# A change to a kernel

A Trainium2 kernel in Tile. Each change is traced through the code before it is run; then its result is given, and at the end why.

## The reference

~~~python
import numpy as np
def setup_inputs():
    B, H, S = (2, 8, 2112)
    max_rel = 16
    return {'logits': np.random.randn(B, H, S, S).astype(np.float32), 'rel_bias': np.random.randn(H, 2 * max_rel + 1).astype(np.float32)}
def reference(logits, rel_bias):
    B, H, S, _ = logits.shape
    max_rel = 16
    pos = np.arange(S)
    rel = pos[:, None] - pos[None, :]
    rel_clipped = np.clip(rel, -max_rel, max_rel) + max_rel
    bias = rel_bias[:, rel_clipped].copy()
    logits = logits + bias[None, :, :, :]
    logits = logits - logits.max(axis=-1, keepdims=True)
    exp = np.exp(logits)
    return (exp / exp.sum(axis=-1, keepdims=True)).astype(np.float32)
import numpy as _np_drawn
_drawn = setup_inputs
def setup_inputs():
    _np_drawn.random.seed(92544728)
    return _drawn()
~~~

## The kernel

This version passes the check below.

~~~python
from contextlib import ExitStack
import concourse.bass as bass
import concourse.tile as tile
from concourse import bass_utils, mybir
from concourse._compat import with_exitstack
FP32 = mybir.dt.float32
I32 = mybir.dt.int32
ACTF = mybir.ActivationFunctionType
ALU = mybir.AluOpType
ENG = mybir.EngineType
@with_exitstack
def kernel_body(
    ctx: ExitStack,
    tc: tile.TileContext,
    logits: bass.AP,
    rel_bias: bass.AP,
    out: bass.AP,
):
    nc = tc.nc
    P = 128
    B, H, S, S2 = logits.shape
    assert S == S2
    MR = 16
    W = 2 * MR + 1
    RP = H * S // P
    NB = S // RP
    assert NB * RP == S and RP * P == H * S and P // NB == H
    FW = S + RP - 1
    BIG = 3.0e38
    NBUF = 4
    R = 6
    M = NBUF // B
    G = M * R
    K = RP // G
    assert K * G == RP
    SW = S + G - 1
    DV = 4
    io = ctx.enter_context(tc.tile_pool(name="io", bufs=1))
    X = [io.tile([P, R * S], FP32, tag=f"X{b}", name=f"X{b}") for b in range(NBUF)]
    F2 = io.tile([P, SW + 1], FP32, tag="F2", name="F2")
    pid = io.tile([P, 2], I32, tag="pid", name="pid")
    own = io.tile([P, W + 2 * NB + 1], FP32, tag="own", name="own")
    rbK, rest, reg = own[:, 0:W], own[:, W : W + NB], own[:, W + NB : W + 2 * NB + 1]
    nmax = io.tile([P, NBUF * R], FP32, tag="nmax", name="nmax")
    tot = io.tile([P, NBUF * R], FP32, tag="tot", name="tot")
    rec = io.tile([P, NBUF * R], FP32, tag="rec", name="rec")
    num = rec[:, 0 : NB + 1]
    ps = ctx.enter_context(tc.tile_pool(name="ps", bufs=1, space=bass.MemoryType.PSUM))
    F = ps.tile([P, 2560], FP32, tag="F", name="F")
    Z = ps.tile([P, 512], FP32, tag="Z", name="Z")
    zc = [0]
    def small(n):
        zc[0] += 16 * -(-n // 16)
        return Z[:, zc[0] - 16 * -(-n // 16) : zc[0] - 16 * -(-n // 16) + n]
    eq, lt = (small(NB) for _ in range(2))
    hsel = small(H)
    le, gt = (small(NB + 1) for _ in range(2))
    qh = small(2)
    def view(t, offset, dims):
        return bass.AP(tensor=t.tensor, offset=t.offset + offset, ap=[[list(t.ap[0])[0], P]] + dims)
    def rows(t, k, m):
        return bass.AP(
            tensor=t.tensor, offset=t.offset + (m // M) * (H * S * S) + (m % M) * R * S + k * (G * S), ap=[[RP * S, P], [1, R * S]],
        )
    with tc.tile_critical(no_gpsimd_drain=True):
        ld = [nc.alloc_semaphore(f"ld{b}") for b in range(NBUF)]
        st = [nc.alloc_semaphore(f"st{b}") for b in range(NBUF)]
        added = nc.alloc_semaphore("added")
        expd = nc.alloc_semaphore("expd")
        scaled = nc.alloc_semaphore("scaled")
        inv = nc.alloc_semaphore("inv")
        rb = nc.alloc_semaphore("rb")
        zero = nc.alloc_semaphore("zero")
        idx = nc.alloc_semaphore("idx")
        dve = nc.alloc_semaphore("dve")
        def take(eng, sem, n):
            eng.wait_ge(sem, n).then_inc(sem, -n)
        def load(k, m):
            nc.sync.dma_start(out=X[m][:, :], in_=rows(logits, k, m)).then_inc(ld[m], 16)
        def store(k, m):
            take(nc.scalar, scaled, R)
            nc.scalar.dma_start(out=rows(out, k, m), in_=X[m][:, :]).then_inc(st[m], 16)
        for m in range(NBUF):
            load(0, m)
        with nc.Fori(0, K - 1, 1, engines=[ENG.SP]) as k:
            for m in range(NBUF):
                take(nc.sync, st[m], 16)
                load(k + 1, m)
        for m in range(NBUF):
            take(nc.sync, st[m], 16)
        v = nc.vector
        done = [0]
        def then(ins):
            done[0] += 1
            ins.then_inc(dve, 1)
        def settle():
            take(v, dve, done[0])
            done[0] = 0
        Q = 32
        step = list(F2.ap[0])[0]
        T = F2[:, 0 : H * W]
        v.memset(T, 0.0).then_inc(zero, 1)
        nc.scalar.wait_ge(zero, 1)
        nc.scalar.dma_start(
            out=bass.AP(tensor=F2.tensor, offset=F2.offset, ap=[[Q * step, P // Q], [1, H * W]]),
            in_=bass.AP(tensor=rel_bias.tensor, offset=rel_bias.offset, ap=[[0, P // Q], [1, H * W]]),
        ).then_inc(rb, 16)
        nc.gpsimd.iota(pid[:, :], pattern=[[0, 2]], base=0, channel_multiplier=1).then_inc(idx, 1)
        nc.gpsimd.iota(
            num, pattern=[[1, NB + 1]], base=0, channel_multiplier=0,
            allow_small_or_imprecise_dtypes=True,
        ).then_inc(idx, 1)
        v.wait_ge(idx, 2)
        then(v.tensor_scalar(out=pid[:, 0:1], in0=pid[:, 0:1], scalar1=NB - 1, scalar2=None, op0=ALU.bitwise_and))
        then(v.tensor_scalar(out=pid[:, 1:2], in0=pid[:, 1:2], scalar1=4, scalar2=H - 1,
                             op0=ALU.logical_shift_right, op1=ALU.bitwise_and))
        settle()
        then(v.tensor_copy(out=qh, in_=pid[:, :]))
        settle()
        q, h = qh[:, 0:1], qh[:, 1:2]
        for o, n, s, op in ((eq, NB, q, ALU.is_equal), (lt, NB, q, ALU.is_lt), (hsel, H, h, ALU.is_equal),
                            (le, NB + 1, q, ALU.is_le), (gt, NB + 1, q, ALU.is_gt)):
            then(v.tensor_scalar(out=o, in0=num[:, 0:n], scalar1=s, scalar2=None, op0=op))
        v.wait_ge(rb, 16)
        then(v.stream_shuffle(out=T, in_=T, mask=[0] * Q))
        settle()
        heads = view(F2, H * W, [[W, H], [1, W]])
        then(v.tensor_tensor(out=heads, in0=view(F2, 0, [[W, H], [1, W]]), in1=view(hsel, 0, [[1, H], [0, W]]),
                             op=ALU.mult))
        settle()
        then(v.tensor_reduce(out=rbK, in_=view(F2, H * W, [[1, W], [W, H]]), axis=mybir.AxisListType.X, op=ALU.add))
        settle()
        low, high = rbK[:, W - 1 : W], rbK[:, 0:1]
        C0 = RP - 1 - MR
        bands = view(F, C0, [[RP, NB], [1, W]])
        then(v.tensor_scalar(out=rest, in0=lt, scalar1=low, scalar2=None, op0=ALU.mult))
        then(v.tensor_scalar(out=reg, in0=le, scalar1=low, scalar2=None, op0=ALU.mult))
        settle()
        then(v.scalar_tensor_tensor(out=rest, in0=gt[:, 0:NB], scalar=high, in1=rest, op0=ALU.mult, op1=ALU.add))
        then(v.scalar_tensor_tensor(out=reg, in0=gt, scalar=high, in1=reg, op0=ALU.mult, op1=ALU.add))
        then(v.tensor_tensor(out=bands, in0=view(eq, 0, [[1, NB], [0, W]]), in1=view(rbK, W - 1, [[0, NB], [-1, W]]),
                             op=ALU.mult))
        settle()
        then(v.tensor_tensor(out=bands, in0=bands, in1=view(rest, 0, [[1, NB], [0, W]]), op=ALU.add))
        then(v.tensor_copy(out=view(F, C0 + W, [[RP, NB - 1], [1, RP - W]]),
                           in_=view(reg, 1, [[1, NB - 1], [0, RP - W]])))
        then(v.tensor_copy(out=F[:, 0:C0], in_=reg[:, 0:1].to_broadcast([P, C0])))
        last = C0 + W + (NB - 1) * RP
        then(v.tensor_copy(out=F[:, last:FW], in_=reg[:, NB : NB + 1].to_broadcast([P, FW - last])))
        settle()
        def window(k):
            then(v.tensor_copy(out=F2[:, 0:SW], in_=F[:, bass.ds(RP - G - k * G, SW)]))
            settle()
        def row(m, i):
            return X[m][:, i * S : (i + 1) * S]
        def col(t, m, i, n=1):
            c = m * R + i
            return t[:, c : c + n]
        def add(m):
            take(v, ld[m], 16)
            for i in range(R):
                x = G - 1 - (m % M) * R - i
                v.tensor_tensor_reduce(
                    out=row(m, i), in0=row(m, i), in1=F2[:, x : x + S],
                    scale=-1.0, scalar=BIG, op0=ALU.add, op1=ALU.min, accum_out=col(nmax, m, i),
                ).then_inc(added, 1)
        def exps(m):
            for i in range(R):
                if i < R - 1:
                    nc.scalar.wait_ge(added, i + 1)
                else:
                    take(nc.scalar, added, R)
                nc.scalar.activation(
                    out=row(m, i), in_=row(m, i), func=ACTF.Exp, scale=-1.0, bias=col(nmax, m, i),
                    accum_out=col(tot, m, i),
                ).then_inc(expd, 1)
        def scales_begin(eng, m):
            if m < NBUF - 1:
                eng.wait_ge(inv, m + 1)
            else:
                take(eng, inv, NBUF)
        def scale(m):
            take(v, expd, R)
            v.reciprocal(out=col(rec, m, 0, R), in_=col(tot, m, 0, R)).then_inc(inv, 1 if m < NBUF - 1 else NBUF + 1)
            scales_begin(v, m)
            for i in range(DV):
                v.tensor_scalar_mul(out=row(m, i), in0=row(m, i), scalar1=col(rec, m, i)).then_inc(scaled, 1)
        def scale_rest(m):
            scales_begin(nc.scalar, m)
            for i in range(DV, R):
                nc.scalar.activation(
                    out=row(m, i), in_=row(m, i), func=ACTF.Copy, scale=col(rec, m, i),
                ).then_inc(scaled, 1)
        with nc.Fori(0, K, 1, engines=[ENG.DVE]) as k:
            window(k)
            for m in range(NBUF):
                add(m)
                scale(m)
        with nc.Fori(0, K, 1, engines=[ENG.Activation]) as k:
            for m in range(NBUF):
                exps(m)
                scale_rest(m)
                store(k, m)
_INS = ['logits', 'rel_bias']
_OUTS = [((2, 8, 2112, 2112), 'float32')]
def kernel(**inputs):
    import numpy as _np
    import concourse.bacc as _bacc
    import concourse.tile as _tile
    from concourse import mybir as _mybir
    from concourse.bass_utils import run_bass_kernel_spmd as _run
    nc = _bacc.Bacc("TRN2", target_bir_lowering=False, num_devices=1)
    arrays, args = {}, []
    for name in _INS:
        a = _np.ascontiguousarray(inputs[name])
        if a.dtype.kind in "iu":
            a = a.astype(_np.int64)
        arrays[f"in_{name}_dram"] = a
        args.append(nc.dram_tensor(f"in_{name}_dram", a.shape, _mybir.dt.from_np(a.dtype), kind="ExternalInput").ap())
    for i, (shape, dtype) in enumerate(_OUTS):
        dt = _mybir.dt.from_np(_np.dtype(dtype))
        args.append(nc.dram_tensor(f"out_{i}_dram", shape, dt, kind="ExternalOutput").ap())
    with _tile.TileContext(nc) as tc:
        kernel_body(tc, *args)
    r = _run(nc, [arrays], core_ids=[0])
    got = tuple(r.results[0][f"out_{i}_dram"] for i in range(len(_OUTS)))
    return got[0]
~~~

## The check

Each version is built for the chip and then run in the instruction-level simulator with its race detector on. The run must end, and the outputs must be finite and agree with the reference within bounds. A version can fail by a data race, a semaphore race, a deadlock, NaN or inf, wrong values, a read of memory that it has not written, or a refusal by the build. The simulator fills memory that was never written with NaN and refuses most reads of bytes that still belong to an earlier tile. Tile gives a tile its slot at its first write; tiles of one tag take their slots in the order in which the code first writes them, while other ready work may be reordered; a deadlock over slots is found when the kernel is built.

## Change 1, to the kernel above

~~~diff
--- before.py
+++ after.py
@@ -35,14 +35,16 @@
     assert K * G == RP
     SW = S + G - 1
     DV = 4
+    HOLD = 9
     io = ctx.enter_context(tc.tile_pool(name="io", bufs=1))
-    X = [io.tile([P, R * S], FP32, tag=f"X{b}", name=f"X{b}") for b in range(NBUF)]
+    XX = io.tile([P, NBUF * R * S], FP32, tag="X", name="X")
+    X = [XX[:, b * R * S : (b + 1) * R * S] for b in range(NBUF)]
     F2 = io.tile([P, SW + 1], FP32, tag="F2", name="F2")
     pid = io.tile([P, 2], I32, tag="pid", name="pid")
     own = io.tile([P, W + 2 * NB + 1], FP32, tag="own", name="own")
     rbK, rest, reg = own[:, 0:W], own[:, W : W + NB], own[:, W + NB : W + 2 * NB + 1]
-    nmax = io.tile([P, NBUF * R], FP32, tag="nmax", name="nmax")
-    tot = io.tile([P, NBUF * R], FP32, tag="tot", name="tot")
+    nmax = io.tile([P, M * R], FP32, tag="nmax", name="nmax")
+    tot = io.tile([P, M * R], FP32, tag="tot", name="tot")
     rec = io.tile([P, NBUF * R], FP32, tag="rec", name="rec")
     num = rec[:, 0 : NB + 1]
     ps = ctx.enter_context(tc.tile_pool(name="ps", bufs=1, space=bass.MemoryType.PSUM))
@@ -58,13 +60,16 @@
     qh = small(2)
     def view(t, offset, dims):
         return bass.AP(tensor=t.tensor, offset=t.offset + offset, ap=[[list(t.ap[0])[0], P]] + dims)
-    def rows(t, k, m):
+    def rows(t, k, b, c):
         return bass.AP(
-            tensor=t.tensor, offset=t.offset + (m // M) * (H * S * S) + (m % M) * R * S + k * (G * S), ap=[[RP * S, P], [1, R * S]],
+            tensor=t.tensor, offset=t.offset + b * (H * S * S) + c * (R * S) + k * (G * S),
+            ap=[[RP * S, P], [1, R * S]],
         )
     with tc.tile_critical(no_gpsimd_drain=True):
         ld = [nc.alloc_semaphore(f"ld{b}") for b in range(NBUF)]
-        st = [nc.alloc_semaphore(f"st{b}") for b in range(NBUF)]
+        st = [nc.alloc_semaphore(f"st{c}") for c in range(M)]
+        stored = nc.alloc_semaphore("stored")
+        landed = nc.alloc_semaphore("landed")
         added = nc.alloc_semaphore("added")
         expd = nc.alloc_semaphore("expd")
         scaled = nc.alloc_semaphore("scaled")
@@ -72,22 +77,24 @@
         rb = nc.alloc_semaphore("rb")
         zero = nc.alloc_semaphore("zero")
         idx = nc.alloc_semaphore("idx")
+        pad = nc.alloc_semaphore("pad")
         dve = nc.alloc_semaphore("dve")
         def take(eng, sem, n):
             eng.wait_ge(sem, n).then_inc(sem, -n)
         def load(k, m):
-            nc.sync.dma_start(out=X[m][:, :], in_=rows(logits, k, m)).then_inc(ld[m], 16)
-        def store(k, m):
-            take(nc.scalar, scaled, R)
-            nc.scalar.dma_start(out=rows(out, k, m), in_=X[m][:, :]).then_inc(st[m], 16)
+            nc.sync.dma_start(out=X[m], in_=rows(logits, k, m // M, m % M)).then_inc(ld[m], 16)
         for m in range(NBUF):
             load(0, m)
+        nc.sync.sem_inc(stored, M)
         with nc.Fori(0, K - 1, 1, engines=[ENG.SP]) as k:
             for m in range(NBUF):
-                take(nc.sync, st[m], 16)
+                take(nc.sync, st[m % M], 16)
+                nc.sync.sem_inc(stored, 1)
                 load(k + 1, m)
         for m in range(NBUF):
-            take(nc.sync, st[m], 16)
+            take(nc.sync, st[m % M], 16)
+            nc.sync.sem_inc(stored, 1)
+        nc.sync.sem_inc(landed, 1)
         v = nc.vector
         done = [0]
         def then(ins):
@@ -153,54 +160,58 @@
             settle()
         def row(m, i):
             return X[m][:, i * S : (i + 1) * S]
-        def col(t, m, i, n=1):
-            c = m * R + i
-            return t[:, c : c + n]
+        def col(t, c, i, n=1):
+            return t[:, c * R + i : c * R + i + n]
         def add(m):
             take(v, ld[m], 16)
+            if m == 0:
+                for _ in range(HOLD):
+                    v.sem_inc(pad, 1)
+                take(v, pad, HOLD)
             for i in range(R):
                 x = G - 1 - (m % M) * R - i
                 v.tensor_tensor_reduce(
                     out=row(m, i), in0=row(m, i), in1=F2[:, x : x + S],
-                    scale=-1.0, scalar=BIG, op0=ALU.add, op1=ALU.min, accum_out=col(nmax, m, i),
+                    scale=-1.0, scalar=BIG, op0=ALU.add, op1=ALU.min, accum_out=col(nmax, m % M, i),
                 ).then_inc(added, 1)
-        def exps(m):
-            for i in range(R):
-                if i < R - 1:
-                    nc.scalar.wait_ge(added, i + 1)
-                else:
-                    take(nc.scalar, added, R)
-                nc.scalar.activation(
-                    out=row(m, i), in_=row(m, i), func=ACTF.Exp, scale=-1.0, bias=col(nmax, m, i),
-                    accum_out=col(tot, m, i),
-                ).then_inc(expd, 1)
-        def scales_begin(eng, m):
-            if m < NBUF - 1:
-                eng.wait_ge(inv, m + 1)
+        def so_far(eng, sem, n, last):
+            if n < last:
+                eng.wait_ge(sem, n)
             else:
-                take(eng, inv, NBUF)
+                take(eng, sem, n)
         def scale(m):
+            c = m % M
             take(v, expd, R)
-            v.reciprocal(out=col(rec, m, 0, R), in_=col(tot, m, 0, R)).then_inc(inv, 1 if m < NBUF - 1 else NBUF + 1)
-            scales_begin(v, m)
+            v.reciprocal(out=col(rec, c, 0, R), in_=col(tot, c, 0, R)).then_inc(inv, 1 if c < M - 1 else M + 1)
+            so_far(v, inv, c + 1, M)
             for i in range(DV):
-                v.tensor_scalar_mul(out=row(m, i), in0=row(m, i), scalar1=col(rec, m, i)).then_inc(scaled, 1)
-        def scale_rest(m):
-            scales_begin(nc.scalar, m)
-            for i in range(DV, R):
-                nc.scalar.activation(
-                    out=row(m, i), in_=row(m, i), func=ACTF.Copy, scale=col(rec, m, i),
-                ).then_inc(scaled, 1)
+                if i == DV - 1:
+                    take(v, stored, 1)
+                v.tensor_scalar_mul(out=row(m, i), in0=row(m, i), scalar1=col(rec, c, i)).then_inc(scaled, 1)
         with nc.Fori(0, K, 1, engines=[ENG.DVE]) as k:
             window(k)
             for m in range(NBUF):
                 add(m)
                 scale(m)
-        with nc.Fori(0, K, 1, engines=[ENG.Activation]) as k:
-            for m in range(NBUF):
-                exps(m)
-                scale_rest(m)
-                store(k, m)
+        a = nc.scalar
+        a.preload_act_table(ACTF.Exp)
+        with nc.Fori(0, B * K, 1, engines=[ENG.Activation]) as p:
+            k, b = p // B, p % B
+            half = XX[:, bass.ds(b * (M * R * S), M * R * S)]
+            for c in range(M):
+                x = [half[:, (c * R + i) * S : (c * R + i + 1) * S] for i in range(R)]
+                for i in range(R):
+                    so_far(a, added, c * R + i + 1, M * R)
+                    a.activation(
+                        out=x[i], in_=x[i], func=ACTF.Exp, scale=-1.0, bias=col(nmax, c, i),
+                        accum_out=col(tot, c, i),
+                    ).then_inc(expd, 1)
+                so_far(a, inv, c + 1, M)
+                for i in range(DV, R):
+                    a.activation(out=x[i], in_=x[i], func=ACTF.Copy, scale=col(rec, c, i)).then_inc(scaled, 1)
+                so_far(a, scaled, (c + 1) * R, M * R)
+                a.dma_start(out=rows(out, k, b, c), in_=half[:, c * R * S : (c + 1) * R * S]).then_inc(st[c], 16)
+        take(a, landed, 1)
 _INS = ['logits', 'rel_bias']
 _OUTS = [((2, 8, 2112, 2112), 'float32')]
 def kernel(**inputs):
~~~

### Trace

1. The hunks, in order.
- `HOLD = 9`. The four tiles `X{b}` become one tile `XX` with static slices `X[b]`. `nmax` and `tot` shrink from 24 to 12 columns, while `rec` stays at 24.
- `rows(t, k, b, c)` takes batch and chunk separately.
- `st` goes from four semaphores to two. `stored`, `landed` and `pad` are new.
- SP adds `sem_inc(stored, M)`, one `stored` per `st` take, and `landed` at the end.
- `col` is indexed by `c`. `add(0)` gets the pad sequence. `scale` uses `c`, `so_far`, and a take of `stored` before row 3.
- The ACT loop runs `B * K` trips with `half` at a runtime offset. A table preload precedes it and a `landed` take follows it.

2. Constants: RP = 132, NB = 16, M = 2, G = 12, K = 11, SW = 2123. In bytes per partition, `XX` is 4·6·2112·4 = 202752 and `F2` is 2124·4 = 8496, together 211248. `pid` is 8, `own` 66·4 = 264, `nmax` and `tot` 48 each, `rec` 96. With each rounded up to 32 this adds 32 + 288 + 64 + 64 + 96 = 544, so the total is 211792. The usable space is about 208 KiB (about 212,800), so it fits. `num = rec[:, 0:17]` still lies inside 24 columns.

3. Addresses. Does ACT touch the same rows as DVE? ACT trip p has k = p // 2, b = p % 2, and chunk c is m = 2b + c. `half` starts at b·2·6·2112, and row (c·6 + i)·2112 inside it equals X[m] row i. The output offset is b·H·S·S + c·R·S + k·G·S, the old formula with m // M = b and m % M = c. The last trip, p = 21, gives k = 10, b = 1; the end of `half` is 24·2112, the end of the tile. Bounds hold. A runtime offset was already used on `F` and in `rows`; here it is in the free dimension of SBUF, and dim 0 stays the partitions.

4. `added`. DVE adds 6 for m = 0, and ACT waits for 1 to 6. DVE then blocks on `take(v, expd, R)`. For m = 1 the count goes 7 to 12, and ACT takes 12 before its last Exp. Can m = 2 increment before that take? DVE needs `expd` 6 for m = 1, whose last increment comes from the Exp behind the take, so no. The count restarts at 0.

5. `inv`. At c = 0 the reciprocal adds 1, and both engines wait for 1. At c = 1 it adds 3, making 4; each engine waits for 2 and subtracts 2. Whichever subtracts first leaves 2, enough for the other. The next reciprocal, m = 2, follows `expd` from Exps that ACT issues after its own take. The count is 0 there, so DVE's wait for 1 really means its own reciprocal.

6. `scaled`. At c = 0, 4 from DVE and 2 from ACT meet ACT's wait for 6. Could DVE's increments for m = 1 fill in? `scale(1)` needs Exps that ACT issues only after this wait. At c = 1 the take is at 12. Every wait needs all increments so far, so each store sees all six rows finished.

7. Shared statistics columns. `nmax` chunk 0 is rewritten in `add(2)`, after `expd` for m = 0 was taken. `tot` chunk 0 is rewritten by ACT's Exp for m = 2, gated by `added` from `add(2)`; that follows DVE's wait on `inv` for the m = 0 reciprocal. `rec` chunk 0 is rewritten at m = 2 after `expd`; ACT's Copy readers of m = 0 were counted in `scaled` before ACT went on, and so were DVE's readers. No access is left unordered here.

8. `st` shared by two buffers. Number the stores j = 4k + m. Stores j and j + 2 increment the same `st[c]`, and the Trainium skill's DMA page warns that two DMAs in flight on one semaphore can satisfy a wait wrongly. Can both be in flight? DVE's scale j takes one `stored` before row 3. The credit is 2 plus one per SP take. Scale 2 has had two credits consumed, so it needs SP's third unit, given after `take(nc.sync, st[0], 16)`. Without row 3, `scaled` cannot reach the store's threshold. So store j + 2 is issued only after store j's count of 16 was taken. At j = 43, 44 units are needed and 2 + 42 are available once store 41 was taken. In all 46 are given and 44 taken; the remainder is never waited on.

9. `stored` itself. SP's third unit can arrive before or after DVE's take for j = 1. Is that wait ambiguous? Only SP increments, in program order, and only DVE subtracts, in its own order. Wait j passes exactly when at least j + 1 units have been given. An early unit leaves the value at 2 rather than 1, and the take for j = 2 still needs that same third unit. The implied order holds in either interleaving. This is the one place where an increment and a subtraction on one semaphore are unordered, so a conservative detector could object; the counts show no wrong release.

10. Loads. SP's (k, m) take is for store 4k + m, the one from X[m], and `load(k + 1, m)` follows it. `ld[m]` was taken by DVE long before. Refills are safe, and the values match the buffer DVE processes.

11. Deadlock. DVE at scale 2 waits for store 0, which ACT already issued before its c = 1 Exps. SP is past its initial loads and is waiting on exactly `st[0]`. At the end SP takes stores 40 to 43 as `st` 0, 1, 0, 1, raises `landed`, and ACT ends. Nothing cycles.

12. Pad: nine DVE increments of 1, then a take of 9, return to 0 on one engine. The preload changes no data; Exp is in a set that holds copy as filler. The Trainium skill does not say what form that builder call takes.

13. Weighing: memory ordering, counts, addresses and space all close. The riskiest new access is the store on the shared `st[c]`, closed by `take(v, stored, 1)` before row 3. Remaining doubt lies in the credit-style `stored` under the detector and in the runtime `p // B`, `p % B` addressing. The forecast is a pass.

Verdict before the run: it passes the check (chance of passing: 70 in 100).

### Result

The version passed the check. It also gave the right result on a Trainium2 chip.

## Why change 1 passed

A near version read memory that it had not written, or went out of bounds:

~~~text
RuntimeError: Attempt to read data for sbuf tensor tot_63 (id: 11) accessed memory that's uninitialized
~~~

From that version to this one (the hunks that bear on the fault; one other is left out):

~~~diff
--- before.py
+++ after.py
@@ -43,6 +44,6 @@
     own = io.tile([P, W + 2 * NB + 1], FP32, tag="own", name="own")
     rbK, rest, reg = own[:, 0:W], own[:, W : W + NB], own[:, W + NB : W + 2 * NB + 1]
-    nmax = io.tile([P, NBUF * R], FP32, tag="nmax", name="nmax")
-    tot = io.tile([P, NBUF * R], FP32, tag="tot", name="tot")
+    nmax = io.tile([P, M * R], FP32, tag="nmax", name="nmax")
+    tot = io.tile([P, M * R], FP32, tag="tot", name="tot")
     rec = io.tile([P, NBUF * R], FP32, tag="rec", name="rec")
     num = rec[:, 0 : NB + 1]
@@ -60,11 +61,14 @@
     def view(t, offset, dims):
         return bass.AP(tensor=t.tensor, offset=t.offset + offset, ap=[[list(t.ap[0])[0], P]] + dims)
-    def rows(t, k, m):
+    def rows(t, k, b, c):
         return bass.AP(
-            tensor=t.tensor, offset=t.offset + (m // M) * (H * S * S) + (m % M) * R * S + k * (G * S), ap=[[RP * S, P], [1, R * S]],
+            tensor=t.tensor, offset=t.offset + b * (H * S * S) + c * (R * S) + k * (G * S),
+            ap=[[RP * S, P], [1, R * S]],
         )
     with tc.tile_critical(no_gpsimd_drain=True):
         ld = [nc.alloc_semaphore(f"ld{b}") for b in range(NBUF)]
-        st = [nc.alloc_semaphore(f"st{b}") for b in range(NBUF)]
+        st = [nc.alloc_semaphore(f"st{c}") for c in range(M)]
+        stored = nc.alloc_semaphore("stored")
+        landed = nc.alloc_semaphore("landed")
         added = nc.alloc_semaphore("added")
         expd = nc.alloc_semaphore("expd")
@@ -74,20 +78,22 @@
         zero = nc.alloc_semaphore("zero")
         idx = nc.alloc_semaphore("idx")
+        pad = nc.alloc_semaphore("pad")
         dve = nc.alloc_semaphore("dve")
         def take(eng, sem, n):
             eng.wait_ge(sem, n).then_inc(sem, -n)
         def load(k, m):
-            nc.sync.dma_start(out=X[m], in_=rows(logits, k, m)).then_inc(ld[m], 16)
-        def store(k, m):
-            take(nc.scalar, scaled, R)
-            nc.scalar.dma_start(out=rows(out, k, m), in_=X[m]).then_inc(st[m], 16)
+            nc.sync.dma_start(out=X[m], in_=rows(logits, k, m // M, m % M)).then_inc(ld[m], 16)
         for m in range(NBUF):
             load(0, m)
+        nc.sync.sem_inc(stored, M)
         with nc.Fori(0, K - 1, 1, engines=[ENG.SP]) as k:
             for m in range(NBUF):
-                take(nc.sync, st[m], 16)
+                take(nc.sync, st[m % M], 16)
+                nc.sync.sem_inc(stored, 1)
                 load(k + 1, m)
         for m in range(NBUF):
-            take(nc.sync, st[m], 16)
+            take(nc.sync, st[m % M], 16)
+            nc.sync.sem_inc(stored, 1)
+        nc.sync.sem_inc(landed, 1)
         v = nc.vector
         done = [0]
@@ -155,42 +161,32 @@
         def row(m, i):
             return X[m][:, i * S : (i + 1) * S]
-        def col(t, m, i, n=1):
-            c = m * R + i
-            return t[:, c : c + n]
+        def col(t, c, i, n=1):
+            return t[:, c * R + i : c * R + i + n]
         def add(m):
             take(v, ld[m], 16)
+            if m == 0:
+                for _ in range(HOLD):
+                    v.sem_inc(pad, 1)
+                take(v, pad, HOLD)
             for i in range(R):
                 x = G - 1 - (m % M) * R - i
                 v.tensor_tensor_reduce(
                     out=row(m, i), in0=row(m, i), in1=F2[:, x : x + S],
-                    scale=-1.0, scalar=BIG, op0=ALU.add, op1=ALU.min, accum_out=col(nmax, m, i),
+                    scale=-1.0, scalar=BIG, op0=ALU.add, op1=ALU.min, accum_out=col(nmax, m % M, i),
                 ).then_inc(added, 1)
-        def exps(m):
-            for i in range(R):
-                if i < R - 1:
-                    nc.scalar.wait_ge(added, i + 1)
-                else:
-                    take(nc.scalar, added, R)
-                nc.scalar.activation(
-                    out=row(m, i), in_=row(m, i), func=ACTF.Exp, scale=-1.0, bias=col(nmax, m, i),
-                    accum_out=col(tot, m, i),
-                ).then_inc(expd, 1)
-        def scales_begin(eng, m):
-            if m < NBUF - 1:
-                eng.wait_ge(inv, m + 1)
+        def so_far(eng, sem, n, last):
+            if n < last:
+                eng.wait_ge(sem, n)
             else:
-                take(eng, inv, NBUF)
+                take(eng, sem, n)
         def scale(m):
+            c = m % M
             take(v, expd, R)
-            v.reciprocal(out=col(rec, m, 0, R), in_=col(tot, m, 0, R)).then_inc(inv, 1 if m < NBUF - 1 else NBUF + 1)
-            scales_begin(v, m)
+            v.reciprocal(out=col(rec, c, 0, R), in_=col(tot, c, 0, R)).then_inc(inv, 1 if c < M - 1 else M + 1)
+            so_far(v, inv, c + 1, M)
             for i in range(DV):
-                v.tensor_scalar_mul(out=row(m, i), in0=row(m, i), scalar1=col(rec, m, i)).then_inc(scaled, 1)
-        def scale_rest(m):
-            scales_begin(nc.scalar, m)
-            for i in range(DV, R):
-                nc.scalar.activation(
-                    out=row(m, i), in_=row(m, i), func=ACTF.Copy, scale=col(rec, m, i),
-                ).then_inc(scaled, 1)
+                if i == DV - 1:
+                    take(v, stored, 1)
+                v.tensor_scalar_mul(out=row(m, i), in0=row(m, i), scalar1=col(rec, c, i)).then_inc(scaled, 1)
         with nc.Fori(0, K, 1, engines=[ENG.DVE]) as k:
             window(k)
@@ -198,20 +194,23 @@
                 add(m)
                 scale(m)
-        with nc.Fori(0, K, 1, engines=[ENG.Activation]) as k:
-            with nc.Fori(0, NBUF // M, 1, engines=[ENG.Activation]) as h2:
-                o = h2 * (M * R * S)
-                for c in range(M):
-                    for i in range(R):
-                        if i < R - 1:
-                            nc.scalar.wait_ge(added, i + 1)
-                        else:
-                            take(nc.scalar, added, R)
-                        x = XX[:, bass.ds(o + (c * R + i) * S, S)]
-                        nc.scalar.activation(out=x, in_=x, func=ACTF.Exp, scale=-1.0, bias=col(nmax, c, i), accum_out=col(tot, c, i)).then_inc(expd, 1)
-                    scales_begin(nc.scalar, c)
-                    for i in range(DV, R):
-                        x = XX[:, bass.ds(o + (c * R + i) * S, S)]
-                        nc.scalar.activation(out=x, in_=x, func=ACTF.Copy, scale=col(rec, c, i)).then_inc(scaled, 1)
-                    store(k, c)
+        a = nc.scalar
+        a.preload_act_table(ACTF.Exp)
+        with nc.Fori(0, B * K, 1, engines=[ENG.Activation]) as p:
+            k, b = p // B, p % B
+            half = XX[:, bass.ds(b * (M * R * S), M * R * S)]
+            for c in range(M):
+                x = [half[:, (c * R + i) * S : (c * R + i + 1) * S] for i in range(R)]
+                for i in range(R):
+                    so_far(a, added, c * R + i + 1, M * R)
+                    a.activation(
+                        out=x[i], in_=x[i], func=ACTF.Exp, scale=-1.0, bias=col(nmax, c, i),
+                        accum_out=col(tot, c, i),
+                    ).then_inc(expd, 1)
+                so_far(a, inv, c + 1, M)
+                for i in range(DV, R):
+                    a.activation(out=x[i], in_=x[i], func=ACTF.Copy, scale=col(rec, c, i)).then_inc(scaled, 1)
+                so_far(a, scaled, (c + 1) * R, M * R)
+                a.dma_start(out=rows(out, k, b, c), in_=half[:, c * R * S : (c + 1) * R * S]).then_inc(st[c], 16)
+        take(a, landed, 1)
 _INS = ['logits', 'rel_bias']
 _OUTS = [((2, 8, 2112, 2112), 'float32')]
~~~

In this change DVE is unrolled over four buffers while ACT runs a loop whose body knows only `c`, so both must name the same statistics columns. They do: `scale` sets `c = m % M` and reads `col(tot, c, 0, R)`, `add` writes `col(nmax, m % M, i)`, and ACT writes `col(tot, c, i)`. For m = 2 both use columns 0 to 5.

In the near version ACT already wrote `col(tot, c, i)`, columns 0 to 11 only, while DVE's reciprocal read `col(tot, m, 0, R)`. At m = 2 that is columns 12 to 17 of a 24-column tile, written by nobody. The message names `tot_63` as uninitialized, and the reciprocal is the only instruction that reads `tot`. The deciding rule, no read of unwritten bytes, is the simulator's.

Reusing columns and `st[c]` needs order. `so_far(v, inv, c + 1, M)` makes DVE see the chunk 0 reciprocal finish before `add(2)` lets ACT rewrite `tot`. `take(v, stored, 1)` before row 3 holds store j + 2 until SP has taken store j's full 16, which rules out the early pass that the Trainium skill's DMA page warns of for two DMAs in flight on one semaphore. The near version's unchanged `scales_begin(nc.scalar, c)` never subtracted from `inv`, so on the second half ACT could pass on old counts; the run stopped at the read of `tot`, so it does not show that second fault.

The trace in hindsight. The forecast was right. One number in step 2 is off: 8496 is not a multiple of 32, so `F2` rounds up to 8512 and the total is 211808, not 211792. It still fits in about 208 KiB (about 212,800). Step 8 decided it: 2 + 42 = 44 units are available once store 41 is taken, 44 are needed by j = 43, and 46 are given in all. Step 7 checked the reused `nmax`, `tot` and `rec` columns for order; the agreement of DVE's and ACT's column indices, which the near version broke, was only implied there. The pass settles the open doubts of steps 9, 12 and 13 for this kernel: the detector accepts the credit use of `stored`, the build accepts `preload_act_table`, and `p // B`, `p % B` address correctly. The chip run also gave the right result.

To carry over. When one engine's unrolled loop becomes a runtime loop over fewer indices, check that every shared statistics column and semaphore count uses the same reduced index on both engines. Where buffers come to share a DMA semaphore and each wait on it is for one DMA's 16, check that a later DMA cannot be issued before the earlier one's full 16 has arrived.
